# A change to a kernel

A Trainium2 kernel in Tile. Each change is traced through the code before it is run; then its result is given, and at the end why.

## The inputs

From the reference program:

~~~python
D_MODEL = 2048
BATCH = 1
SEQ = 256
DEPTH = 1
N_META = 16
D_MIX = 2 * D_MODEL
D_CONV = D_MIX // 2
CONV_GROUPS = 16
SHORT_CONV_W = 3
D_SSM = D_MIX - D_CONV
SSM_HEAD_DIM = 64
SSM_HEADS = D_SSM // SSM_HEAD_DIM
SSM_GROUPS = 8
SSM_HEADS_PER_GROUP = SSM_HEADS // SSM_GROUPS
SSM_STATE = 128
SSM_CONV_W = 4
CHUNK = 128
SSD_FRONT_PAD = CHUNK - N_META
D_XBC = D_SSM + 2 * SSM_GROUPS * SSM_STATE
D_IN_PROJ = 3 * D_CONV + D_SSM + D_XBC + SSM_HEADS
D_FF = 4 * D_MODEL
EPS = 1e-6
DT_MIN = 1e-3
DT_MAX = 1e-1
kernel_name = "hymba_shortconv_ssd_hybrid_layer"
_first_inputs = setup_inputs
_narrow_inputs = setup_inputs
~~~

The reference program's inputs, by name, type and shape:

~~~text
x: float32 [1, 256, 2048]
meta_tokens: float32 [16, 2048]
w_in: float32 [1, 2048, 12320]
short_conv_w: float32 [1, 3, 2048]
conv_norm_g: float32 [1, 2048]
ssm_conv_w: float32 [1, 4, 4096]
ssm_conv_b: float32 [1, 4096]
dt_bias: float32 [1, 32]
a_log: float32 [1, 32]
d_skip: float32 [1, 32]
ssm_norm_g: float32 [1, 2048]
w_out: float32 [1, 4096, 2048]
pre_mix_g: float32 [1, 2048]
post_mix_g: float32 [1, 2048]
pre_mlp_g: float32 [1, 2048]
post_mlp_g: float32 [1, 2048]
w_ff1: float32 [1, 2048, 8192]
w_ff2: float32 [1, 8192, 2048]
~~~

## The kernel

This version passes the check below. Parts that the changes do not touch are left out, as marked.

~~~python
from contextlib import ExitStack
import numpy as np
import concourse.bass as bass
import concourse.tile as tile
from concourse import mybir
from concourse._compat import with_exitstack
F32 = mybir.dt.float32
F32R = mybir.dt.float32r
AF = mybir.ActivationFunctionType
ALU = mybir.AluOpType
AX = mybir.AxisListType
P = 128
D = 2048
SEQ = 256
META = 16
T = SEQ + META
KD = D // P
DFF = 4 * D
NFF = DFF // P
NCONV = 16
TCARGS = dict(schedule_with_timeline_sim=True)
NGRP = 8
EPS = 1e-6
O_B, O_C, O_V, O_Z, O_X = 0, 2048, 4096, 6144, 8192
O_SB, O_SC, O_DT = 10240, 11264, 12288
V_G0, V_GCN, V_GSN, V_SCW, V_CW, V_CB, V_DSK, V_DTB, V_AL = (
    0, 16, 32, 48, 96, 224, 256, 272, 273)
NV = 274
C_ID, C_MASK, C_REP, C_SEL, C_M4, C_HOT, C_NS = (
    0, 128, 256, 384, 392, 396, 402)
NCST = 786
def bc(ap, axis, shape):
    return ap.unsqueeze(axis).broadcast_to(shape)
@with_exitstack
def hymba_layer(ctx: ExitStack, tc: tile.TileContext, ht, x, meta, vec, cst, g1, g2, g3,
                w_in, w_out, w_ff1, w_ff2, out):
    nc = tc.nc
    PSUM = bass.MemoryType.PSUM
    mm = nc.tensor.matmul
    tr = nc.tensor.transpose
    stt = nc.vector.scalar_tensor_tensor
    ts = nc.vector.tensor_scalar
    mul = nc.vector.tensor_mul
    act = nc.scalar.activation
    const = ctx.enter_context(tc.tile_pool(name="const", bufs=1))
    ring = ctx.enter_context(tc.tile_pool(name="ring", bufs=3))
    yctx = ctx.enter_context(ExitStack())
    nrm = yctx.enter_context(tc.tile_pool(name="nrm", bufs=1, side="right"))
    pm = ctx.enter_context(tc.tile_pool(name="pm", bufs=4, space=PSUM))
    pa = ctx.enter_context(tc.tile_pool(name="pa", bufs=3, space=PSUM))
    pn = ctx.enter_context(tc.tile_pool(name="pn", bufs=1, space=PSUM))
    def banks(i):
        if i % 2 == 0:
            return [pm.tile([P, 512], F32, tag="mm", name="mm") for _ in range(4)]
        return ([pa.tile([P, 512], F32, tag="aux", name="mm") for _ in range(3)]
                + [pn.tile([P, 512], F32, tag="n", name="mm")])
    def auxbank():
        return pa.tile([P, 512], F32, tag="aux", name="aux")
    def rsqrt(r, v, t):
        act(t, v, AF.Sqrt)
        nc.vector.reciprocal(r, t)
        stt(t, r, -0.5, v, op0=ALU.mult, op1=ALU.mult)
        mul(t, t, r)
        stt(r, t, 1.5, r, op0=ALU.add, op1=ALU.mult)
    aux, clock = [], [0]
    def later(delay, fn):
        aux.append((clock[0] + delay, fn))
    def chain(steps):
        if steps:
            (delay, fn), rest = steps[0], steps[1:]
            def run():
                fn()
                chain(rest)
            later(delay, run)
    def pump():
        clock[0] += 1
        due = [a for a in aux if a[0] <= clock[0]]
        if due:
            first = min(due, key=lambda a: a[0])
            aux.remove(first)
            first[1]()
    def drain():
        while aux:
            pump()
    def kp(w, k0, nk, c0, n):
        return w[k0 * P:(k0 + nk) * P, c0:c0 + n].rearrange("(k p) n -> p k n", p=P)
    groups = []
# ... lines 88 to 90 left out
    pieces = []
# ... lines 92 to 99 left out
    k_out = [2 * (8 * half + 2 * q + i) for q in range(4) for half in range(2) for i in range(2)]
    k_ff = list(range(0, NFF, 2))
    base_out = len(pieces)
    pieces += [(2, [(0, 1024, kp(w_out, k, 2, 1024 * h, 1024))]) for h in range(2) for k in k_out]
    base_ff1 = len(pieces)
    pieces += [(4, [(0, 512, kp(w_ff1, 4 * j, 4, 512 * n, 512))]) for n in range(16) for j in range(4)]
    base_ff2 = len(pieces)
    pieces += [(2, [(0, 1024, kp(w_ff2, k, 2, 1024 * h, 1024))]) for h in range(2) for k in k_ff]
    parts = {}
    def fetch(i):
        nk = pieces[i][0]
        got = []
        for t, d, n in (("raw", F32, 3), ("wh", F32R, 3), ("wl", F32R, 2)):
            if i == base_ff1 - 1 and t != "raw":
                pool, n = last, 1
            elif t == "wl" and i >= base_out + 2 and i % 3 == (1 if i < base_ff1 else 2):
                pool, n = wl3, 1
            else:
                pool = ring
            tile_ = pool.tile([P, 2048], d, tag=t, name=t, bufs=n)
            got.append(tile_.rearrange("p (k n) -> p k n", k=nk))
        return got
    def rows_in(i, raw, ks):
        for lo, hi, src in pieces[i][1]:
            nc.sync.dma_start(raw[:, ks, lo:hi], src[:, ks])
    def halve(raw, wh, wl, ks):
        nc.scalar.copy(wh[:, ks], raw[:, ks])
        nc.vector.tensor_sub(wl[:, ks], raw[:, ks], wh[:, ks])
    def load(i):
        if i >= len(pieces) or i in parts:
            return
        nk = pieces[i][0]
        raw, wh, wl = fetch(i)
        rows_in(i, raw, slice(0, nk))
        step = 1 if base_ff1 < i < base_ff1 + 3 else nk // 2
        for k in range(0, nk, step):
            halve(raw, wh, wl, slice(k, k + step))
        parts[i] = (wh, wl)
    def piece(i):
        for d in range(3):
            load(i + d)
        return parts[i]
    vec_sb = const.tile([P, NV], F32, name="vec_sb")
    cst_sb = const.tile([P, NCST], F32, name="cst_sb")
    ident = cst_sb[:, C_ID:C_ID + P]
    ones = const.tile([P, P], F32, name="ones")
    nc.vector.memset(ones, 1.0)
    nsel = nrm.tile([P, 6, 64], F32R, name="nsel")
    hot = nrm.tile([P, 6, P], F32R, name="hot")
    rhl = nrm.tile([P, SEQ], F32R, name="rhl")
    def vcol(i):
        return vec_sb[:, i:i + 1]
    ybuf = yctx.enter_context(tc.tile_pool(name="ybuf", bufs=1, side="right"))
    yt = [ybuf.tile([P, 2, SEQ], F32, tag=f"y{i}", name=f"y{i}") for i in range(16)]
    def scratch(tag, dtype=F32):
        t = nrm.tile([P, 2, SEQ], dtype, tag=tag, name=tag)
        return t.rearrange("p a b -> p (a b)")
    quarters = {}
    def sumsq(q, y2, rows):
# ... lines 159 to 165 left out
        def products():
            if q not in quarters:
                quarters[q] = [pn.tile([P, 512], F32, tag="n", name="nps"), 0]
            ps, n = quarters[q]
            for t, row in enumerate(rows):
                for s_ in (sqh, sql):
                    mm(ps[:64, :SEQ], lhsT=nsel[:, row], rhs=s_[:, t * SEQ:(t + 1) * SEQ],
                       start=(n == 0), stop=(n == 11))
                    n += 1
            quarters[q][1] = n
            if n == 12:
                norm_rows(q)
                chain([(8 if i == 0 else 1, lambda i=i: norm_apply(q, i)) for i in range(4)])
        later(5, products)
    def norm_rows(q):
        ps = quarters[q][0]
        v = scratch("nv")[:64, :SEQ]
        rt = scratch("nr")[:64]
        r, t = rt[:, :SEQ], rt[:, SEQ:]
        ts(v, ps[:64, :SEQ], EPS, None, op0=ALU.add)
        rsqrt(r, v, t)
        nc.vector.tensor_copy(rhl[:64], r)
        nc.vector.tensor_sub(rhl[32:64], r[32:64], rhl[32:64])
    def norm_apply(q, i):
        rb = auxbank()
        if i < 2:
            y2, gcol, slots = yt[2 * q + i], V_GCN + 4 * q + 2 * i, (2 * i, 2 * i + 1)
        else:
            y2, gcol, slots = yt[8 + 2 * q + i - 2], V_GSN + 4 * q + 2 * (i - 2), (2 + i,)
        for n, slot in enumerate(slots):
            mm(rb[:, n * SEQ:(n + 1) * SEQ], lhsT=hot[:, slot], rhs=rhl, start=True, stop=True)
        for t in range(2):
            n = t if i < 2 else 0
            stt(y2[:, t], y2[:, t], vcol(gcol + t), rb[:, n * SEQ:(n + 1) * SEQ],
                op0=ALU.mult, op1=ALU.mult)
    with ExitStack() as p1:
        xp = p1.enter_context(tc.tile_pool(name="xp", bufs=1, side="right"))
        sp = p1.enter_context(tc.tile_pool(name="sp", bufs=1))
        XH = [xp.tile([P, T], F32R, name=f"XH{k}") for k in range(KD)]
        XL = [xp.tile([P, T], F32R, name=f"XL{k}") for k in range(KD)]
        R0 = xp.tile([P, T], F32, name="R0")
        R0sq = xp.tile([P, T], F32, name="R0sq")
        dtt = xp.tile([P, 4, 32], F32, name="dtt")
        hlx = xp.tile([P, 2, P], F32, name="hlx")
        ah = xp.tile([P, 2, 4, P], F32R, name="ah")
        ecs = xp.tile([P, 2, 32], F32, name="ecs")
        carry = xp.tile([P, 32], F32, name="carry")
        xs0 = sp.tile([P, 2, T], F32, tag="xs", name="hs0", bufs=2)
        hs = [xs0[:, 0], xs0[:, 1]] + [yt[k].rearrange("p a b -> p (a b)")[:, :T] for k in range(2, KD)]
        wdt = sp.tile([P, 2, 256], F32, tag="xd", name="wdt").rearrange("p a b -> p (a b)")
        warm = xp.tile([P, 1], F32, name="warm")
        act(warm, ones[:, 0:1], AF.Square)
        nc.sync.dma_start(vec_sb, vec)
        nc.gpsimd.dma_start(cst_sb, cst)
        nc.gpsimd.dma_start(wdt.rearrange("p (k n) -> p k n", k=KD), kp(w_in, 0, KD, O_DT, 32))
        rq = xp.tile([P, 3, 3], F32, name="rq")
        def split_input(k):
            if k % 4 == 0:
                first.append(fetch(k // 4))
                parts[k // 4] = first[-1][1:]
            one = slice(k % 4, k % 4 + 1)
            nc.sync.dma_start(hs[k], ht[k * P:(k + 1) * P, :])
            rows_in(k // 4, first[-1][0], one)
            halve(*first[-1], one)
            act(XH[k], hs[k], AF.Copy, scale=vcol(V_G0 + k))
            stt(XL[k], hs[k], vcol(V_G0 + k), XH[k].bitcast(F32), op0=ALU.mult, op1=ALU.subtract)
        first = []
        def norm_input(k):
            xg = sp.tile([P, T], F32, tag="acc", name="xg", bufs=3)
            stt(xg, hs[k], vcol(V_G0 + k), R0, op0=ALU.mult, op1=ALU.mult)
            nc.scalar.copy(XH[k], xg)
            nc.vector.tensor_sub(XL[k], xg, XH[k])
        def input_norms():
            v, r, t = rq[:, 0], rq[:, 1], rq[:, 2]
            nc.vector.memset(v, 0.0)
            for i, (src, n) in enumerate(((meta, META), (x[:P], P), (x[P:], P))):
                xn = ring.tile([P, 2048], F32, tag="raw", name="xn")[:n]
                nc.sync.dma_start(xn, src)
                act(xn, xn, AF.Square, accum_out=v[:n, i:i + 1])
            ts(v, v, 1.0 / D, EPS, op0=ALU.mult, op1=ALU.add)
            rsqrt(r, v, t)
            dg = sp.tile([P, T], F32, tag="th", name="dg", bufs=2)
            ps = auxbank()
            for i, (lo, n) in enumerate(((0, META), (META, P), (META + P, P))):
                ts(dg[:n, lo:lo + n], ident[:n, :n], r[:n, i:i + 1], None, op0=ALU.mult)
                mm(ps[:, lo:lo + n], lhsT=ones[:n], rhs=dg[:n, lo:lo + n], start=True, stop=True)
            nc.scalar.copy(R0, ps[:, :T])
            act(R0sq, R0, AF.Square)
        def small(tag, dtype=F32):
            if tag not in ("e", "d", "sts"):
                return scratch(tag, dtype)
            shape = [P, 2, 256] if tag == "sts" else [P, 4, P]
            t = sp.tile(shape, dtype, tag=tag, name="dt_" + tag, bufs=2 if tag == "d" else 1)
            return t.rearrange("p a b -> p (a b)")
        dts = {}
        def dt_proj():
# ... lines 262 to 276 left out
            dts["dv"] = dv
        def dt_softplus(step):
            if step == 0:
                dts.update(zip(("e", "s", "q", "p", "dt"),
                               (small(n)[:32, :T] for n in ("sq", "nv", "nr", "e", "d"))))
            v, e, s_, q_, p_, dt_ = (dts[n] for n in ("dv", "e", "s", "q", "p", "dt"))
            if step == 0:
                stt(e, v, -1.0, v, op0=ALU.mult, op1=ALU.max)
                act(e, e, AF.Exp, scale=-1.0)
                ts(q_, e, 2.0, None, op0=ALU.add)
                nc.vector.reciprocal(q_, q_)
            elif step == 1:
                mul(s_, e, q_)
                mul(q_, s_, s_)
                ts(p_, q_, 1.0 / 15.0, None, op0=ALU.mult)
            elif step < 5:
                for n in ((13, 11), (9, 7), (5, 3))[step - 2]:
                    stt(p_, p_, 1.0 / n, q_, op0=ALU.add, op1=ALU.mult)
            else:
                stt(p_, p_, 1.0, s_, op0=ALU.add, op1=ALU.mult)
                ts(v, v, 0.0, None, op0=ALU.max)
                stt(dt_, p_, 2.0, v, op0=ALU.mult, op1=ALU.add)
        def dt_decay():
# ... lines 300 to 304 left out
            an = sp.tile([32, 1], F32, tag="an", name="an")
# ... lines 306 to 314 left out
            dl = sp.tile([32, 32], F32, tag="dl", name="dl")
            act(an, acs[:32, META + P - 1:META + P], AF.Exp)
            ts(dl, ident[:32, :32], an, None, op0=ALU.mult)
            dts.update(acs=acs, dd=dd, dl=dl)
        def dt_flip():
            dt_, dd = dts["dt"], dts["dd"]
            tq = auxbank()
# ... lines 322 to 333 left out
            nc.scalar.copy(carry, tq[:, 192:224])
        def dt_stack():
            acs = dts["acs"]
            rep = auxbank()
# ... lines 338 to 344 left out
            for c in range(2):
# ... lines 346 to 351 left out
                for lo, hi in ((64, 96), (96, 128)):
                    nc.vector.tensor_copy(ah[lo:hi, c], bc(m4[lo:hi], 2, [32, 4, P]))
        def dt_consts():
            ts(vec_sb[:, V_CW:V_DSK], vec_sb[:, V_CW:V_DSK], 0.5, None, op0=ALU.mult)
            nc.vector.tensor_copy(nsel.rearrange("p i m -> p (i m)"), cst_sb[:, C_NS:C_NS + 384])
            for i in range(6):
                nc.vector.tensor_copy(hot[:, i], cst_sb[:, C_HOT + i:C_HOT + i + 1].broadcast_to([P, P]))
            nc.vector.memset(rhl.bitcast(F32), 0.0)
        pers = p1.enter_context(tc.tile_pool(name="pers", bufs=1))
        xem, bmt = [], []
        for i in range(2):
            a = pers.tile([P, 256], F32, name=f"xem{i}")
            b = pers.tile([P, P], F32, name=f"bmt{i}")
# ... lines 365 to 368 left out
        def conv4(ps, ft, width, off, dst):
            n = off + width
            raw = sp.tile([P, T], F32, tag="ev", name="ev", bufs=2)
            nc.scalar.copy(raw[:, :n], ps)
            acc = sp.tile([P, T], F32, tag="acc", name="acc", bufs=3)[:, :width]
            th = sp.tile([P, T], F32, tag="th", name="th", bufs=2)[:, :width]
# ... lines 375 to 383 left out
        def silu2(dst, z):
            th = sp.tile([P, T], F32, tag="th", name="th", bufs=2)
            act(th[:, :SEQ], z, AF.Tanh, scale=0.5)
            stt(dst, th[:, :SEQ], 1.0, z, op0=ALU.add, op1=ALU.mult)
        def first_gate(g, t):
            mul(sz[g][:, t], sz[g][:, t], R0[:, META:])
            silu2(sz[g][:, t], sz[g][:, t])
        def heads(ap):
            return ap.rearrange("p (h d) -> p h d", h=4)
        def ssd(g, xs, bf, cf):
            xe, bm = xem[g % 2], bmt[g % 2]
            sel = cst_sb[:, C_SEL + g:C_SEL + g + 1]
            xd = sp.tile([P, 2, 256], F32, tag="xd", name="xd")
            xe1 = sp.tile([P, 256], F32, tag="xe1", name="xe1")
            b1 = sp.tile([P, P], F32, tag="b1", name="b1")
            cb = sp.tile([P, 2, P], F32, tag="cb", name="cb")
            sts = sp.tile([P, 2, 256], F32, tag="sts", name="sts")
            yk = sp.tile([P, 2, 256], F32, tag="e", name="yk")
            ds = []
            got = {}
            def dts_of(i, n):
                return bc(dtt[:n, i, 4 * g:4 * g + 4], 2, [n, 4, 64])
            def flip_x():
                t1 = auxbank()
                for c in range(2):
                    for t in range(2):
                        tr(t1[:, (2 * c + t) * P:(2 * c + t + 1) * P],
                           xs[:, t, META + P * c:META + P * (c + 1)], ident)
                for c in range(2):
                    mul(heads(xd[:, c]), heads(t1[:, c * 256:(c + 1) * 256]), dts_of(c, P))
                mul(heads(xe1), heads(t1[:, 0:256]), dts_of(2, P))
            def flip_b():
                t2 = auxbank()
                for t in range(2):
                    tr(t2[:META, t * P:(t + 1) * P], xs[:, t, :META], ident)
                tr(t2[:META, 256:384], bf[:, :META], ident)
                tr(t2[:, 384:512], bf[:, META:META + P], ident)
                mul(heads(xe[:META]), heads(t2[:META, 0:256]), dts_of(3, META))
                nc.scalar.copy(bm[:META], t2[:META, 256:384])
                nc.scalar.copy(b1, t2[:, 384:512])
            def c_times_b():
                cbp = auxbank()
                for c in range(2):
                    mm(cbp[:, c * P:(c + 1) * P], lhsT=bf[:, META + P * c:META + P * (c + 1)],
                       rhs=cf[:, P * c:P * (c + 1)], start=True, stop=True)
                mul(cb, cbp[:, :256].rearrange("p (a b) -> p a b", a=2),
                    bc(cst_sb[:, C_MASK:C_MASK + P], 1, [P, 2, P]))
            def states():
                s_ = auxbank()
                mm(s_[:, 0:256], lhsT=bm, rhs=xe, start=True, stop=True)
                mm(s_[:, 256:512], lhsT=b1, rhs=xe1, start=True, stop=True)
                nc.scalar.copy(sts[:, 0], s_[:, 0:256])
                mul(heads(sts[:, 1]), heads(sts[:, 0]), bc(carry[:, 4 * g:4 * g + 4], 2, [P, 4, 64]))
                nc.vector.tensor_add(sts[:, 1], sts[:, 1], s_[:, 256:512])
            def within(c):
                def run():
                    lg = sp.tile([P, P], F32R, tag="lg", name="lg", bufs=2)
                    ts(lg, hlx[:, c], sel, None, op0=ALU.mult)
                    def products():
                        pd = auxbank()
                        mm(pd, lhsT=lg, rhs=ah[:, c].rearrange("p r l -> p (r l)"), start=True, stop=True)
                        d_ = sp.tile([P, 4, P], F32, tag="d", name="d_", bufs=2)
                        df = d_.rearrange("p r l -> p (r l)")
                        ts(df, pd, 0.0, None, op0=ALU.min)
                        act(df, df, AF.Exp)
                        ds.append(d_)
                        mul(d_, d_, bc(cb[:, c], 1, [P, 4, P]))
                    later(1, products)
                return run
            def from_start():
                po = auxbank()
                for c in range(2):
                    mm(po[:, 256 * c:256 * (c + 1)], lhsT=cf[:, P * c:P * (c + 1)], rhs=sts[:, c],
                       start=True, stop=True)
                for c in range(2):
                    mul(heads(yk[:, c]), heads(po[:, 256 * c:256 * (c + 1)]),
                        bc(ecs[:, c, 4 * g:4 * g + 4], 2, [P, 4, 64]))
            def outputs(c):
                if c == 0:
                    got["y"] = auxbank()
                for t in range(2):
                    for j in range(2):
                        r = 2 * t + j
                        mm(got["y"][64 * j:64 * (j + 1), t * 256 + c * P:t * 256 + (c + 1) * P],
                           lhsT=xd[:, c, r * 64:(r + 1) * 64], rhs=ds[c][:, r], start=True, stop=True)
            def flip_y():
                yo = auxbank()
                for c in range(2):
                    for t in range(2):
                        tr(yo[:, t * 256 + c * P:t * 256 + (c + 1) * P], yk[:, c, t * P:(t + 1) * P], ident)
                y2 = yt[8 + g]
                nc.vector.tensor_add(y2, y2, yo.rearrange("p (t l) -> p t l", t=2))
                stt(y2, sz.pop(g), 0.5, y2, op0=ALU.mult, op1=ALU.mult)
            def gate():
                y2 = yt[8 + g]
                for t in range(2):
                    stt(y2[:, t], xs[:, t, META:], vcol(V_DSK + 2 * g + t),
                        got["y"][:, t * SEQ:(t + 1) * SEQ], op0=ALU.mult, op1=ALU.add)
            def norm():
                sumsq(g // 2, yt[8 + g], (4 + g % 2,))
            chain([(5, flip_x), (1, flip_b), (1, c_times_b), (1, within(0)),
                   (1, states), (1, within(1)), (1, from_start), (1, lambda: outputs(0)), (1, lambda: outputs(1)),
                   (0, gate), (1, flip_y), (1, norm)])
        def product(o, wh, wl, k, f, kk, lo):
            fs = slice(f * P, (f + 1) * P)
            mm(o, lhsT=wh[:, k, fs], rhs=XH[kk][:, lo:], start=(kk == 0), stop=False)
            mm(o, lhsT=wh[:, k, fs], rhs=XL[kk][:, lo:], start=False, stop=False)
            mm(o, lhsT=wl[:, k, fs], rhs=XH[kk][:, lo:], start=False, stop=(kk == KD - 1))
        t_lo = {"z": META, "b": META, "c": META - 2, "v": META - 2}
        for gi, (kind, idx) in enumerate(groups):
            raw_x = gi < 4
            ps = banks(0)
            if kind == "s":
                xs = sp.tile([P, 2, T], F32, tag="xs", name="xs", bufs=2)
                bf = sp.tile([P, T], F32, tag="bf", name="bf", bufs=2)
                cf = sp.tile([P, SEQ], F32, tag="cf", name="cf", bufs=2)
            elif kind == "z":
                for g in (2 * idx, 2 * idx + 1):
                    sz[g] = sp.tile([P, 2, SEQ], F32, tag="sz", name="sz", bufs=2)
            elif kind == "c":
                cs_t = sp.tile([P, 4, SEQ + 2], F32, tag="cs", name="cs_t")
            for j in range(4):
                if gi == 0:
                    for k in range(4 * (j + (j > 0)), min(4 * j + 8, KD)):
                        split_input(k)
                if gi > 0 or j == 3:
                    for d in range(3):
                        load(4 * gi + j + d)
                if gi == 1 and j == 1:
                    input_norms()
                wh, wl = parts[4 * gi + j]
                if gi == 4:
                    for k in range(4 * j, 4 * j + 4):
                        norm_input(k)
                if gi == 0:
                    for k in range(4):
                        for f in range(4):
                            product(ps[f][:, :SEQ], wh, wl, k, f, 4 * j + k, META)
                for f in range(4):
                    if kind == "s":
                        lo = 0 if f < 3 else META - 4
                    else:
                        lo = t_lo[kind]
                    o = ps[f][:, :T - lo]
                    for k in range(4 if gi else 0):
                        product(o, wh, wl, k, f, 4 * j + k, lo)
                    if j < 3:
                        pump()
                        continue
                    if kind == "s":
                        if f < 2:
                            conv4(o, 2 * idx + f, T, 0, xs[:, f])
                        elif f == 2:
                            conv4(o, 16 + idx, T, 0, bf)
                        else:
                            conv4(o, 24 + idx, SEQ, 4, cf)
                    elif kind == "z":
# ... lines 541 to 549 left out
                    elif kind == "v":
                        ft = 4 * idx + f
                        q = sp.tile([P, T], F32, tag="ev", name="q", bufs=2)[:, :SEQ + 2]
# ... lines 553 to 557 left out
                    else:
                        yy = yt[2 * idx + f // 2][:, f % 2]
                        mul(yy, yy, o)
                        if raw_x:
                            mul(yy, yy, R0[:, META:])
                        if f % 2:
                            later(1, lambda q=idx, i=f // 2: sumsq(q, yt[2 * q + i], (2 * i, 2 * i + 1)))
                    pump()
            if gi == 1:
                steps = [(1, lambda g=g, t=t: first_gate(g, t)) for g in range(2) for t in range(2)]
                steps += [(1, dt_proj)] + [(2 if i < 2 else 1, lambda i=i: dt_softplus(i)) for i in range(6)]
                chain(steps + [(1, dt_decay), (6, dt_stack), (1, dt_flip), (1, dt_consts)])
            if kind == "s":
                ssd(idx, xs, bf, cf)
    jit = ctx.enter_context(tc.tile_pool(name="jit", bufs=3))
    wl3 = ctx.enter_context(tc.tile_pool(name="wl3", bufs=1))
    left = ctx.enter_context(tc.tile_pool(name="left", bufs=1))
    def tok_stationary(base, korder, src, parity, dst, gain, ssq, tail, done, between):
        npc = len(korder)
        split = {}
        def prep(i):
            if i <= 2 * npc:
                load(base + i)
            if i >= 2 * npc or i in split:
                return
            yh = jit.tile([P, 2, SEQ], F32R, tag="jh", name="jh")
            yl = jit.tile([P, 2, SEQ], F32R, tag="jl", name="jl")
            s = src[korder[i % npc] // 2]
            nc.scalar.copy(yh, s)
            nc.vector.tensor_sub(yl, s, yh)
            split[i] = (yh, yl)
        def products(o, h, i, blk, nb):
            ns, bs = slice(512 * nb, 512 * (nb + 1)), slice(blk * P, (blk + 1) * P)
            wh, wl = parts[base + npc * h + i]
            yh, yl = split[npc * h + i]
            for k in range(2):
                first, last = i == 0 and k == 0, i == npc - 1 and k == 1
                mm(o, lhsT=yh[:, k, bs], rhs=wh[:, k, ns], start=first, stop=False)
                mm(o, lhsT=yh[:, k, bs], rhs=wl[:, k, ns], start=False, stop=False)
                mm(o, lhsT=yl[:, k, bs], rhs=wh[:, k, ns], start=False, stop=last)
        def leave(o, h, blk, nb):
            ns = slice(1024 * h + 512 * nb, 1024 * h + 512 * (nb + 1))
            square_sum(o, ssq[:, blk, 2 * h + nb:2 * h + nb + 1])
            if h == 1 and nb == 1:
                mean_square(ssq[:, blk])
            mul(dst[:, blk, ns], o, gain[:, ns])
        for h in range(2):
            four = banks(parity + h)
            ps = [four[:2], four[2:]]
            n = npc - tail if h == 1 else npc - 1
            for i in range(n):
                for d in range(3):
                    prep(npc * h + i + d)
                for blk in range(2):
                    for nb in range(2):
                        products(ps[blk][nb], h, i, blk, nb)
                        pump()
            for i in range(n, npc + (h == 0)):
                prep(npc * h + i)
            prep(npc * (h + 1))
            for blk in range(2):
                for nb in range(2):
                    for i in range(n, npc):
                        products(ps[blk][nb], h, i, blk, nb)
                        pump()
                        if h == 1:
                            between(blk, nb, i - n)
                    leave(ps[blk][nb], h, blk, nb)
                if h == 1:
                    done(blk)
    def square_sum(ap, total):
        junk = left.tile([P, 512], F32, tag="junk", name="junk")
        act(junk, ap, AF.Square, accum_out=total)
    def mean_square(sums):
        nc.vector.reduce_sum(rv[:, 0:1], sums, axis=AX.X)
        ts(rv[:, 0:1], rv[:, 0:1], 1.0 / D, EPS, op0=ALU.mult, op1=ALU.add)
    def rstd(dst):
        rsqrt(dst, rv[:, 0:1], rv[:, 1:2])
    hres = left.tile([P, 2, D], F32, name="hres")
    ssq = left.tile([P, 3, 2, 4], F32, name="ssq")
    rr = left.tile([P, 3, 2], F32, name="rr")
    rv = left.tile([P, 2], F32, name="rv")
    R2 = left.tile([P, SEQ], F32, name="R2")
    dg2 = left.tile([P, 2, P], F32, name="dg2")
    xpool = ExitStack()
    xr = xpool.enter_context(tc.tile_pool(name="xr", bufs=1))
    xt = [xr.tile([P, D], F32, name=f"xt{blk}") for blk in range(2)]
    last = xpool.enter_context(tc.tile_pool(name="last", bufs=1))
    gains = xpool.enter_context(tc.tile_pool(name="gains", bufs=1))
    g1t = gains.tile([P, D], F32, name="g1t")
    g2t = gains.tile([P, D], F32, name="g2t")
    for t, src in ((g1t, g1), (g2t, g2)):
        nc.scalar.dma_start(t, src.partition_broadcast(P).rearrange("p a b -> p (a b)"))
    for blk in range(2):
        nc.scalar.dma_start(xt[blk], x[blk * P:(blk + 1) * P, :])
    flips = {}
    def residual(blk):
        r = rr[:, 0, blk:blk + 1]
        rstd(r)
        for c in range(4):
            ns = slice(512 * c, 512 * (c + 1))
            stt(hres[:, blk, ns], hres[:, blk, ns], r, xt[blk][:, ns], op0=ALU.mult, op1=ALU.add)
            mul(xt[blk][:, ns], hres[:, blk, ns], g2t[:, ns])
    def flip(blk, c):
        tp = flips[blk][c]
        for k in range(4):
            tr(tp[:, k * P:(k + 1) * P], xt[blk][:, (4 * c + k) * P:(4 * c + k + 1) * P], ident)
    def between(blk, nb, i):
        if blk == 1 and nb == 1 and i < 2:
            if not flips:
                flips[0] = banks(0)
            flip(0, i)
    tok_stationary(base_out, k_out, yt, 0, hres, g1t, ssq[:, 0], 3, residual, between)
    drain()
    flip(0, 2)
    flip(0, 3)
    flips[1] = banks(1)
    xpool.close()
    yctx.close()
    h2pool = ExitStack()
    h2p = h2pool.enter_context(tc.tile_pool(name="h2p", bufs=1, reuse_waits="tile"))
    hbp = ctx.enter_context(tc.tile_pool(name="hbp", bufs=1, side="right"))
    hb = [hbp.tile([P, 2, SEQ], F32, tag=f"h{i}", name=f"h{i}") for i in range(NFF // 2)]
    H2 = {c: [h2p.tile([P, 4, SEQ], F32R, tag=f"h2{a}{c}", name=f"h2{a}{c}") for a in "hl"]
          for c in (2, 3, 0, 1)}
    for c in range(4):
        with tc.high_priority(offset=400 if c == 0 else 0):
            flip(1, c)
            for blk in range(2):
                bs = slice(blk * P, (blk + 1) * P)
                tp = flips[blk][c].rearrange("p (k t) -> p k t", k=4)
                hi, lo = H2[c]
                end_act = nc.scalar.copy(hi[:, :, bs], tp)
                end_dve = nc.vector.tensor_sub(lo[:, :, bs], tp, hi[:, :, bs])
        if c == 0:
            first_dve, first_act = end_dve, end_act
    def second_norm():
        for blk in range(2):
            for nb in range(4):
                square_sum(hres[:, blk, 512 * nb:512 * (nb + 1)], ssq[:, 1, blk, nb:nb + 1])
            mean_square(ssq[:, 1, blk])
            rstd(rr[:, 1, blk:blk + 1])
            ts(dg2[:, blk], ident, rr[:, 1, blk:blk + 1], None, op0=ALU.mult)
        def spread():
            r2p = auxbank()
            for blk in range(2):
                mm(r2p[:, blk * P:(blk + 1) * P], lhsT=ones, rhs=dg2[:, blk], start=True, stop=True)
            nc.scalar.copy(R2, r2p[:, :SEQ])
        later(3, spread)
    tpool = h2pool.enter_context(tc.tile_pool(name="tpool", bufs=2))
    for n in range(16):
        ps = banks(n)
        for j in range(4):
            if n == 0 and j == 0:
                with tc.issue_after(first_dve.ins), tc.issue_after(first_act.ins):
                    piece(base_ff1)
            wh, wl = piece(base_ff1 + 4 * n + j)
            for f in range(4):
                fs = slice(f * P, (f + 1) * P)
                o = ps[f][:, :SEQ]
                for k in range(4):
                    kk = 4 * j + k
                    hh, hl = (t[:, k] for t in H2[j])
                    mm(o, lhsT=wh[:, k, fs], rhs=hh, start=(kk == 0), stop=False)
                    mm(o, lhsT=wh[:, k, fs], rhs=hl, start=False, stop=False)
                    mm(o, lhsT=wl[:, k, fs], rhs=hh, start=False, stop=(kk == KD - 1))
                pump()
                if j == 3:
                    ft = 4 * n + f
                    t_ = tpool.tile([P, SEQ], F32, tag="t", name="t_")
                    stt(t_, o, 0.0, R2, op0=ALU.max, op1=ALU.mult)
                    act(hb[ft // 2][:, ft % 2], t_, AF.Square)
            if n == 0 and j == 1:
                with tc.issue_after(end_act.ins):
                    second_norm()
    h2pool.close()
    fr = ctx.enter_context(tc.tile_pool(name="fr", bufs=1))
    fg = fr.tile([P, 2, D], F32, name="fg")
    g3t = fr.tile([P, D], F32, name="g3t")
    nc.scalar.dma_start(g3t, g3.partition_broadcast(P).rearrange("p a b -> p (a b)"))
    def result(blk):
        r = rr[:, 2, blk:blk + 1]
        rstd(r)
        for nb in range(4):
            ns = slice(512 * nb, 512 * (nb + 1))
            stt(fg[:, blk, ns], fg[:, blk, ns], r, hres[:, blk, ns], op0=ALU.mult, op1=ALU.add)
            nc.sync.dma_start(out[blk * P:(blk + 1) * P, ns], fg[:, blk, ns])
    tok_stationary(base_ff2, k_ff, hb, 0, fg, g3t, ssq[:, 2], 2, result, lambda *a: None)
def _constants():
    c = np.zeros((P, NCST), np.float32)
    p = np.arange(P)
    c[p, C_ID + p] = 1.0
    c[:, C_MASK:C_MASK + P] = np.where(p[None, :] >= p[:, None], 1.0, 0.0)
    c[p % 32, C_REP + p] = 1.0
    for g in range(NGRP):
        c[:, C_SEL + g] = (p % 32) // 4 == g
    for r in range(4):
        c[:, C_M4 + r] = (p % 32) % 4 == r
    for i in range(6):
        c[:, C_HOT + i] = (p % 32 == i) & (p < 64)
        for m in (i, 32 + i):
            c[:, C_NS + 64 * i + m] = 1.0 / 128 if i < 4 else 1.0 / 256
    return c
def kernel(**inputs):
    import concourse.bacc as bacc
    from concourse.bass_utils import run_bass_kernel_spmd
    a = {k: np.asarray(v) for k, v in inputs.items()}
    def cols(v):
        return np.asarray(v).reshape(-1, P).T
    vec = np.concatenate([
        cols(a["pre_mix_g"][0]), cols(a["conv_norm_g"][0]),
        cols(a["ssm_norm_g"][0]),
        *[cols(a["short_conv_w"][0, k]) for k in range(3)],
        *[cols(a["ssm_conv_w"][0, k]) for k in range(4)],
        cols(a["ssm_conv_b"][0]),
        cols(np.repeat(a["d_skip"][0], 64)),
        np.tile(a["dt_bias"][0], 4)[:, None], np.tile(a["a_log"][0], 4)[:, None],
    ], axis=1)
    arrays = {
        "ht": np.ascontiguousarray(np.concatenate([a["meta_tokens"], a["x"][0]], axis=0).T),
        "x": np.ascontiguousarray(a["x"][0]),
        "meta": np.ascontiguousarray(a["meta_tokens"]),
        "vec": np.ascontiguousarray(vec),
        "cst": _constants(),
        "g1": np.ascontiguousarray(a["post_mix_g"]),
        "g2": np.ascontiguousarray(a["pre_mlp_g"]),
        "g3": np.ascontiguousarray(a["post_mlp_g"]),
        "w_in": np.ascontiguousarray(a["w_in"][0]),
        "w_out": np.ascontiguousarray(a["w_out"][0]),
        "w_ff1": np.ascontiguousarray(a["w_ff1"][0]),
        "w_ff2": np.ascontiguousarray(a["w_ff2"][0]),
    }
    nc = bacc.Bacc("TRN2", target_bir_lowering=False, num_devices=1)
    args = [nc.dram_tensor(n, v.shape, F32, kind="ExternalInput").ap() for n, v in arrays.items()]
    args.append(nc.dram_tensor("out", (SEQ, D), F32, kind="ExternalOutput").ap())
    with tile.TileContext(nc, **TCARGS) as tc:
        hymba_layer(tc, *args)
    r = run_bass_kernel_spmd(nc, [arrays], core_ids=[0])
    return r.results[0]["out"].reshape(1, SEQ, D)
~~~

## The check

Each version is built for the chip and then run in the instruction-level simulator with its race detector on. The run must end, and the outputs must be finite and agree with the reference within bounds. A version can fail by a data race, a semaphore race, a deadlock, NaN or inf, wrong values, a read of memory that it has not written, or a refusal by the build. The simulator fills memory that was never written with NaN and refuses most reads of bytes that still belong to an earlier tile. Tile gives a tile its slot at its first write; tiles of one tag take their slots in the order in which the code first writes them, while other ready work may be reordered; a deadlock over slots is found when the kernel is built.

## Change 1, to the kernel above

~~~diff
--- before.py
+++ after.py
@@ -1,4 +1,4 @@
-from contextlib import ExitStack
+from contextlib import ExitStack, nullcontext
 import numpy as np
 import concourse.bass as bass
 import concourse.tile as tile
@@ -18,21 +18,23 @@
 DFF = 4 * D
 NFF = DFF // P
 NCONV = 16
+TAIL = 3
+FL = {(1,0,2):(0,1),(1,1,0):(2,3)}
 TCARGS = dict(schedule_with_timeline_sim=True)
 NGRP = 8
 EPS = 1e-6
 O_B, O_C, O_V, O_Z, O_X = 0, 2048, 4096, 6144, 8192
 O_SB, O_SC, O_DT = 10240, 11264, 12288
-V_G0, V_GCN, V_GSN, V_SCW, V_CW, V_CB, V_DSK, V_DTB, V_AL = (
-    0, 16, 32, 48, 96, 224, 256, 272, 273)
-NV = 274
+V_G0, V_GCN, V_GSN, V_SCW, V_CW, V_CB, V_DSK, V_DTB, V_AL, V_G2 = (
+    0, 16, 32, 48, 96, 224, 256, 272, 273, 274)
+NV = 290
 C_ID, C_MASK, C_REP, C_SEL, C_M4, C_HOT, C_NS = (
     0, 128, 256, 384, 392, 396, 402)
 NCST = 786
 def bc(ap, axis, shape):
     return ap.unsqueeze(axis).broadcast_to(shape)
 @with_exitstack
-def hymba_layer(ctx: ExitStack, tc: tile.TileContext, ht, x, meta, vec, cst, g1, g2, g3,
+def hymba_layer(ctx: ExitStack, tc: tile.TileContext, ht, x, meta, vec, cst, g1, g3,
                 w_in, w_out, w_ff1, w_ff2, out):
     nc = tc.nc
     PSUM = bass.MemoryType.PSUM
@@ -56,11 +58,15 @@
                 + [pn.tile([P, 512], F32, tag="n", name="mm")])
     def auxbank():
         return pa.tile([P, 512], F32, tag="aux", name="aux")
-    def rsqrt(r, v, t):
+    def rsqrt(r, v, t, u, meanwhile=None):
         act(t, v, AF.Sqrt)
+        if meanwhile:
+            meanwhile()
+        else:
+            ts(u, v, -0.5, None, op0=ALU.mult)
         nc.vector.reciprocal(r, t)
-        stt(t, r, -0.5, v, op0=ALU.mult, op1=ALU.mult)
-        mul(t, t, r)
+        mul(t, r, r)
+        mul(t, t, u)
         stt(r, t, 1.5, r, op0=ALU.add, op1=ALU.mult)
     aux, clock = [], [0]
     def later(delay, fn):
@@ -128,12 +134,16 @@
     def load(i):
         if i >= len(pieces) or i in parts:
             return
-        nk = pieces[i][0]
+        nk, ff1 = pieces[i][0], base_ff1 <= i < base_ff2
         raw, wh, wl = fetch(i)
         rows_in(i, raw, slice(0, nk))
-        step = 1 if base_ff1 < i < base_ff1 + 3 else nk // 2
-        for k in range(0, nk, step):
-            halve(raw, wh, wl, slice(k, k + step))
+        for k in range(0, nk, 1 if ff1 else nk // 2):
+            if ff1:
+                g = vcol(V_G2 + (i - base_ff1) % 4 * 4 + k)
+                act(wh[:, k], raw[:, k], AF.Copy, scale=g)
+                stt(wl[:, k], raw[:, k], g, wh[:, k].bitcast(F32), op0=ALU.mult, op1=ALU.subtract)
+            else:
+                halve(raw, wh, wl, slice(k, k + nk // 2))
         parts[i] = (wh, wl)
     def piece(i):
         for d in range(3):
@@ -183,7 +193,7 @@
         rt = scratch("nr")[:64]
         r, t = rt[:, :SEQ], rt[:, SEQ:]
         ts(v, ps[:64, :SEQ], EPS, None, op0=ALU.add)
-        rsqrt(r, v, t)
+        rsqrt(r, v, t, v)
         nc.vector.tensor_copy(rhl[:64], r)
         nc.vector.tensor_sub(rhl[32:64], r[32:64], rhl[32:64])
     def norm_apply(q, i):
@@ -215,9 +225,7 @@
         wdt = sp.tile([P, 2, 256], F32, tag="xd", name="wdt").rearrange("p a b -> p (a b)")
         warm = xp.tile([P, 1], F32, name="warm")
         act(warm, ones[:, 0:1], AF.Square)
-        nc.sync.dma_start(vec_sb, vec)
-        nc.gpsimd.dma_start(cst_sb, cst)
-        nc.gpsimd.dma_start(wdt.rearrange("p (k n) -> p k n", k=KD), kp(w_in, 0, KD, O_DT, 32))
+        nc.sync.dma_start(vec_sb[:, :V_GCN], vec[:, :V_GCN])
         rq = xp.tile([P, 3, 3], F32, name="rq")
         def split_input(k):
             if k % 4 == 0:
@@ -229,6 +237,9 @@
             halve(*first[-1], one)
             act(XH[k], hs[k], AF.Copy, scale=vcol(V_G0 + k))
             stt(XL[k], hs[k], vcol(V_G0 + k), XH[k].bitcast(F32), op0=ALU.mult, op1=ALU.subtract)
+            if k == 8:
+                nc.sync.dma_start(vec_sb[:, V_GCN:], vec[:, V_GCN:])
+                nc.sync.dma_start(cst_sb, cst)
         first = []
         def norm_input(k):
             xg = sp.tile([P, T], F32, tag="acc", name="xg", bufs=3)
@@ -243,7 +254,7 @@
                 nc.sync.dma_start(xn, src)
                 act(xn, xn, AF.Square, accum_out=v[:n, i:i + 1])
             ts(v, v, 1.0 / D, EPS, op0=ALU.mult, op1=ALU.add)
-            rsqrt(r, v, t)
+            rsqrt(r, v, t, v)
             dg = sp.tile([P, T], F32, tag="th", name="dg", bufs=2)
             ps = auxbank()
             for i, (lo, n) in enumerate(((0, META), (META, P), (META + P, P))):
@@ -511,11 +522,13 @@
                         load(4 * gi + j + d)
                 if gi == 1 and j == 1:
                     input_norms()
+                    nc.sync.dma_start(wdt.rearrange("p (k n) -> p k n", k=KD), kp(w_in, 0, KD, O_DT, 32))
                 wh, wl = parts[4 * gi + j]
                 if gi == 4:
                     for k in range(4 * j, 4 * j + 4):
                         norm_input(k)
-                if gi == 0:
+                fmajor = gi > 0 or j == 3
+                if not fmajor:
                     for k in range(4):
                         for f in range(4):
                             product(ps[f][:, :SEQ], wh, wl, k, f, 4 * j + k, META)
@@ -525,7 +538,7 @@
                     else:
                         lo = t_lo[kind]
                     o = ps[f][:, :T - lo]
-                    for k in range(4 if gi else 0):
+                    for k in range(4 if fmajor else 0):
                         product(o, wh, wl, k, f, 4 * j + k, lo)
                     if j < 3:
                         pump()
@@ -566,13 +579,13 @@
             if gi == 1:
                 steps = [(1, lambda g=g, t=t: first_gate(g, t)) for g in range(2) for t in range(2)]
                 steps += [(1, dt_proj)] + [(2 if i < 2 else 1, lambda i=i: dt_softplus(i)) for i in range(6)]
-                chain(steps + [(1, dt_decay), (6, dt_stack), (1, dt_flip), (1, dt_consts)])
+                chain(steps + [(1, dt_decay), (20, dt_stack), (1, dt_flip), (1, dt_consts)])
             if kind == "s":
                 ssd(idx, xs, bf, cf)
     jit = ctx.enter_context(tc.tile_pool(name="jit", bufs=3))
     wl3 = ctx.enter_context(tc.tile_pool(name="wl3", bufs=1))
     left = ctx.enter_context(tc.tile_pool(name="left", bufs=1))
-    def tok_stationary(base, korder, src, parity, dst, gain, ssq, tail, done, between):
+    def tok_stationary(base, korder, src, parity, dst, gain, ssq, r, tail, done, between, late=None):
         npc = len(korder)
         split = {}
         def prep(i):
@@ -596,11 +609,21 @@
                 mm(o, lhsT=yh[:, k, bs], rhs=wl[:, k, ns], start=False, stop=False)
                 mm(o, lhsT=yl[:, k, bs], rhs=wh[:, k, ns], start=False, stop=last)
         def leave(o, h, blk, nb):
-            ns = slice(1024 * h + 512 * nb, 1024 * h + 512 * (nb + 1))
-            square_sum(o, ssq[:, blk, 2 * h + nb:2 * h + nb + 1])
-            if h == 1 and nb == 1:
-                mean_square(ssq[:, blk])
-            mul(dst[:, blk, ns], o, gain[:, ns])
+            i = 2 * h + nb
+            ns = slice(512 * i, 512 * (i + 1))
+            square_sum(o, ssq[:, blk, i:i + 1])
+            v, u = rv[:, blk, 0:1], rv[:, blk, 2:3]
+            if i < 3:
+                mul(dst[:, blk, ns], o, gain[:, ns])
+            if i == 2:
+                mean_square(v, ssq[:, blk, :3])
+                ts(u, v, -0.5, None, op0=ALU.mult)
+            if i == 3:
+                stt(v, ssq[:, blk, 3:], 1.0 / D, v, op0=ALU.mult, op1=ALU.add)
+                stt(u, ssq[:, blk, 3:], -0.5 / D, u, op0=ALU.mult, op1=ALU.add)
+                def last_gain():
+                    mul(dst[:, blk, ns], o, gain[:, ns])
+                rstd(r[:, blk:blk + 1], blk, (lambda: late.append(last_gain)) if late == [blk] else last_gain)
         for h in range(2):
             four = banks(parity + h)
             ps = [four[:2], four[2:]]
@@ -615,28 +638,29 @@
             for i in range(n, npc + (h == 0)):
                 prep(npc * h + i)
             prep(npc * (h + 1))
+            behind = None
             for blk in range(2):
                 for nb in range(2):
                     for i in range(n, npc):
-                        products(ps[blk][nb], h, i, blk, nb)
+                        with tc.issue_after(behind.ins) if behind else nullcontext():
+                            products(ps[blk][nb], h, i, blk, nb)
                         pump()
-                        if h == 1:
-                            between(blk, nb, i - n)
+                        behind = between(blk, nb, i - n) if h == 1 else None
                     leave(ps[blk][nb], h, blk, nb)
                 if h == 1:
                     done(blk)
     def square_sum(ap, total):
         junk = left.tile([P, 512], F32, tag="junk", name="junk")
         act(junk, ap, AF.Square, accum_out=total)
-    def mean_square(sums):
-        nc.vector.reduce_sum(rv[:, 0:1], sums, axis=AX.X)
-        ts(rv[:, 0:1], rv[:, 0:1], 1.0 / D, EPS, op0=ALU.mult, op1=ALU.add)
-    def rstd(dst):
-        rsqrt(dst, rv[:, 0:1], rv[:, 1:2])
+    def mean_square(v, sums):
+        nc.vector.reduce_sum(v, sums, axis=AX.X)
+        ts(v, v, 1.0 / D, EPS, op0=ALU.mult, op1=ALU.add)
+    def rstd(dst, blk, meanwhile=None):
+        rsqrt(dst, *(rv[:, blk, i:i + 1] for i in range(3)), meanwhile)
     hres = left.tile([P, 2, D], F32, name="hres")
     ssq = left.tile([P, 3, 2, 4], F32, name="ssq")
     rr = left.tile([P, 3, 2], F32, name="rr")
-    rv = left.tile([P, 2], F32, name="rv")
+    rv = left.tile([P, 2, 3], F32, name="rv")
     R2 = left.tile([P, SEQ], F32, name="R2")
     dg2 = left.tile([P, 2, P], F32, name="dg2")
     xpool = ExitStack()
@@ -645,58 +669,65 @@
     last = xpool.enter_context(tc.tile_pool(name="last", bufs=1))
     gains = xpool.enter_context(tc.tile_pool(name="gains", bufs=1))
     g1t = gains.tile([P, D], F32, name="g1t")
-    g2t = gains.tile([P, D], F32, name="g2t")
-    for t, src in ((g1t, g1), (g2t, g2)):
-        nc.scalar.dma_start(t, src.partition_broadcast(P).rearrange("p a b -> p (a b)"))
+    nc.scalar.dma_start(g1t, g1.partition_broadcast(P).rearrange("p a b -> p (a b)"))
     for blk in range(2):
         nc.scalar.dma_start(xt[blk], x[blk * P:(blk + 1) * P, :])
-    flips = {}
-    def residual(blk):
+    flips, H2 = {}, {}
+    h2pool = ExitStack()
+    def residual(blk, cs=range(4)):
         r = rr[:, 0, blk:blk + 1]
-        rstd(r)
+        for c in cs:
+            step = P if (blk, c) == (1, 0) else 512
+            for lo in range(512 * c, 512 * (c + 1), step):
+                ns = slice(lo, lo + step)
+                end = stt(hres[:, blk, ns], hres[:, blk, ns], r, xt[blk][:, ns], op0=ALU.mult, op1=ALU.add)
+        return end
+    def flip(blk, c):
+        tp = flips[blk][c].rearrange("p (k t) -> p k t", k=4)
+        bs = slice(blk * P, (blk + 1) * P)
+        hi, lo = (H2[c][:, :, i, bs] for i in range(2))
+        for k in range(4):
+            flips["last"] = tr(tp[:, k], hres[:, blk, (4 * c + k) * P:(4 * c + k + 1) * P], ident)
+        step = 1 if (blk, c) == (1, 0) else 4
+        for k in range(0, 4, step):
+            ks = slice(k, k + step)
+            end_act = nc.scalar.copy(hi[:, ks], tp[:, ks])
+            end_dve = nc.vector.tensor_sub(lo[:, ks], tp[:, ks], hi[:, ks])
+        return end_act, end_dve
+    def open_h2():
+        yctx.close()
+        h2p = h2pool.enter_context(tc.tile_pool(name="h2p", bufs=1, side="right", reuse_waits="tile"))
         for c in range(4):
-            ns = slice(512 * c, 512 * (c + 1))
-            stt(hres[:, blk, ns], hres[:, blk, ns], r, xt[blk][:, ns], op0=ALU.mult, op1=ALU.add)
-            mul(xt[blk][:, ns], hres[:, blk, ns], g2t[:, ns])
-    def flip(blk, c):
-        tp = flips[blk][c]
-        for k in range(4):
-            tr(tp[:, k * P:(k + 1) * P], xt[blk][:, (4 * c + k) * P:(4 * c + k + 1) * P], ident)
+            H2[c] = h2p.tile([P, 4, 2, SEQ], F32R, tag=f"h2{c}", name=f"h2{c}")
+        flips[0] = banks(0)
     def between(blk, nb, i):
-        if blk == 1 and nb == 1 and i < 2:
+        for c in FL.get((blk, nb, i), ()):
             if not flips:
-                flips[0] = banks(0)
-            flip(0, i)
-    tok_stationary(base_out, k_out, yt, 0, hres, g1t, ssq[:, 0], 3, residual, between)
+                open_h2()
+            flip(0, c)
+        return flips.pop("last", None)
+    late = [1]
+    tok_stationary(base_out, k_out, yt, 0, hres, g1t, ssq[:, 0], rr[:, 0], TAIL,
+                   lambda blk: blk or residual(blk), between, late)
     drain()
-    flip(0, 2)
-    flip(0, 3)
     flips[1] = banks(1)
-    xpool.close()
-    yctx.close()
-    h2pool = ExitStack()
-    h2p = h2pool.enter_context(tc.tile_pool(name="h2p", bufs=1, reuse_waits="tile"))
-    hbp = ctx.enter_context(tc.tile_pool(name="hbp", bufs=1, side="right"))
-    hb = [hbp.tile([P, 2, SEQ], F32, tag=f"h{i}", name=f"h{i}") for i in range(NFF // 2)]
-    H2 = {c: [h2p.tile([P, 4, SEQ], F32R, tag=f"h2{a}{c}", name=f"h2{a}{c}") for a in "hl"]
-          for c in (2, 3, 0, 1)}
     for c in range(4):
-        with tc.high_priority(offset=400 if c == 0 else 0):
-            flip(1, c)
-            for blk in range(2):
-                bs = slice(blk * P, (blk + 1) * P)
-                tp = flips[blk][c].rearrange("p (k t) -> p k t", k=4)
-                hi, lo = H2[c]
-                end_act = nc.scalar.copy(hi[:, :, bs], tp)
-                end_dve = nc.vector.tensor_sub(lo[:, :, bs], tp, hi[:, :, bs])
+        if c == 3:
+            with tc.issue_after(first_dve.ins):
+                late[1]()
+        end = residual(1, (c,))
+        end_act, end_dve = flip(1, c)
         if c == 0:
             first_dve, first_act = end_dve, end_act
+    xpool.close()
+    hbp = ctx.enter_context(tc.tile_pool(name="hbp", bufs=1, reuse_waits="tile"))
+    hb = [hbp.tile([P, 2, SEQ], F32, tag=f"h{i}", name=f"h{i}") for i in range(NFF // 2)]
     def second_norm():
         for blk in range(2):
             for nb in range(4):
                 square_sum(hres[:, blk, 512 * nb:512 * (nb + 1)], ssq[:, 1, blk, nb:nb + 1])
-            mean_square(ssq[:, 1, blk])
-            rstd(rr[:, 1, blk:blk + 1])
+            mean_square(rv[:, blk, 0:1], ssq[:, 1, blk])
+            rstd(rr[:, 1, blk:blk + 1], blk)
             ts(dg2[:, blk], ident, rr[:, 1, blk:blk + 1], None, op0=ALU.mult)
         def spread():
             r2p = auxbank()
@@ -704,7 +735,7 @@
                 mm(r2p[:, blk * P:(blk + 1) * P], lhsT=ones, rhs=dg2[:, blk], start=True, stop=True)
             nc.scalar.copy(R2, r2p[:, :SEQ])
         later(3, spread)
-    tpool = h2pool.enter_context(tc.tile_pool(name="tpool", bufs=2))
+    tpool = ctx.enter_context(tc.tile_pool(name="tpool", bufs=2))
     for n in range(16):
         ps = banks(n)
         for j in range(4):
@@ -714,35 +745,35 @@
             wh, wl = piece(base_ff1 + 4 * n + j)
             for f in range(4):
                 fs = slice(f * P, (f + 1) * P)
-                o = ps[f][:, :SEQ]
+                o = ps[f]
                 for k in range(4):
                     kk = 4 * j + k
-                    hh, hl = (t[:, k] for t in H2[j])
-                    mm(o, lhsT=wh[:, k, fs], rhs=hh, start=(kk == 0), stop=False)
-                    mm(o, lhsT=wh[:, k, fs], rhs=hl, start=False, stop=False)
-                    mm(o, lhsT=wl[:, k, fs], rhs=hh, start=False, stop=(kk == KD - 1))
+                    both = H2[j][:, k].rearrange("p i t -> p (i t)")
+                    mm(o, lhsT=wh[:, k, fs], rhs=both, start=(kk == 0), stop=False)
+                    mm(o[:, :SEQ], lhsT=wl[:, k, fs], rhs=both[:, :SEQ], start=False, stop=(kk == KD - 1))
                 pump()
                 if j == 3:
                     ft = 4 * n + f
                     t_ = tpool.tile([P, SEQ], F32, tag="t", name="t_")
-                    stt(t_, o, 0.0, R2, op0=ALU.max, op1=ALU.mult)
+                    nc.scalar.copy(t_, o[:, SEQ:])
+                    nc.vector.tensor_add(t_, t_, o[:, :SEQ])
+                    stt(t_, t_, 0.0, R2, op0=ALU.max, op1=ALU.mult)
                     act(hb[ft // 2][:, ft % 2], t_, AF.Square)
             if n == 0 and j == 1:
                 with tc.issue_after(end_act.ins):
                     second_norm()
     h2pool.close()
-    fr = ctx.enter_context(tc.tile_pool(name="fr", bufs=1))
+    fr = ctx.enter_context(tc.tile_pool(name="fr", bufs=1, side="right"))
     fg = fr.tile([P, 2, D], F32, name="fg")
     g3t = fr.tile([P, D], F32, name="g3t")
     nc.scalar.dma_start(g3t, g3.partition_broadcast(P).rearrange("p a b -> p (a b)"))
     def result(blk):
         r = rr[:, 2, blk:blk + 1]
-        rstd(r)
         for nb in range(4):
             ns = slice(512 * nb, 512 * (nb + 1))
             stt(fg[:, blk, ns], fg[:, blk, ns], r, hres[:, blk, ns], op0=ALU.mult, op1=ALU.add)
             nc.sync.dma_start(out[blk * P:(blk + 1) * P, ns], fg[:, blk, ns])
-    tok_stationary(base_ff2, k_ff, hb, 0, fg, g3t, ssq[:, 2], 2, result, lambda *a: None)
+    tok_stationary(base_ff2, k_ff, hb, 0, fg, g3t, ssq[:, 2], rr[:, 2], 2, result, lambda *a: None)
 def _constants():
     c = np.zeros((P, NCST), np.float32)
     p = np.arange(P)
@@ -772,6 +803,7 @@
         cols(a["ssm_conv_b"][0]),
         cols(np.repeat(a["d_skip"][0], 64)),
         np.tile(a["dt_bias"][0], 4)[:, None], np.tile(a["a_log"][0], 4)[:, None],
+        cols(a["pre_mlp_g"][0]),
     ], axis=1)
     arrays = {
         "ht": np.ascontiguousarray(np.concatenate([a["meta_tokens"], a["x"][0]], axis=0).T),
@@ -780,7 +812,6 @@
         "vec": np.ascontiguousarray(vec),
         "cst": _constants(),
         "g1": np.ascontiguousarray(a["post_mix_g"]),
-        "g2": np.ascontiguousarray(a["pre_mlp_g"]),
         "g3": np.ascontiguousarray(a["post_mlp_g"]),
         "w_in": np.ascontiguousarray(a["w_in"][0]),
         "w_out": np.ascontiguousarray(a["w_out"][0]),
~~~

### Trace

**Step 1. The diff in order.**
- Header: adds `nullcontext`, `TAIL`, `FL`, `V_G2`; `NV` grows to 290; argument `g2` goes, from signature and array list alike.
- `rsqrt`: gains operand `u` and a `meanwhile` hook; touches `r`, `t`, `u`.
- `load`: ff1 pieces are scaled by a `vec_sb` column.
- Start: `vec_sb` loaded in two DMAs, `cst_sb` at `k == 8`, `wdt` (tag `xd`) at `gi == 1`.
- `gi == 0`, `j == 3` becomes f-major.
- The dt chain: the delay before `dt_stack` goes from 6 to 20.
- `leave`: running mean square in `rv[P,2,3]`, gain multiply deferred through `late`.
- `residual`, `flip`, `open_h2`, `between`: transposes read `hres`; `H2` tiles become `[P,4,2,SEQ]`.
- ff1: one 512-column product on hi and lo, sum of halves at the end.
- Pool sides change for `h2p`, `hbp`, `fr`, `tpool`.

**Step 2. `rsqrt` with `u = v`.** Does `ts(u, v, -0.5)` destroy `v` too early? `act(t, v, AF.Sqrt)` reads it first, and Tile orders the overwrite behind that read. Then r·r·(−0.5v) is the old product, and `norm_rows` and `input_norms` do not read `v` again. In `leave`, `u` comes from the i == 2 and i == 3 lines before `rstd`: −0.5·(S/D + EPS) matches `v`.

**Step 3. Moved constant loads.** `split_input` needs columns 0..15, and `vec_sb[:, :V_GCN]` supplies them. `ident` is first needed in `input_norms` at gi 1, after the `k == 8` DMA. `V_G2` is columns 274..289, and the appended `cols(pre_mlp_g)` has 16 columns, so `NV` of 290 agrees. `wdt` is written at gi 1, j 1 and `dt_proj` is pumped in gi 2: written under that name before its use.

**Step 4. Group order, from printed lines.** `groups` is left out, but printed lines pin the first four. At `gi == 0`, `product(ps[f][:, :SEQ], ..., META)` fits only `z` or `b`. `b` does `mul(yy, yy, o)`, reading a `yy` written earlier, so gi 0 is `z`. The branch `if raw_x: mul(yy, yy, R0[:, META:])` with `raw_x = gi < 4` puts a `b` group at gi 3 or sooner. With `c` and `v` ahead of it, that is gi 3.

**Step 5. The delay of 20, by hand.** Let clock 0 be the end of gi 1, where the chain is queued; each group pumps 16 times, and each pump runs at most one function.
- `first_gate`: 1, 2, 3, 4. `dt_proj`: 5. `dt_softplus`: 7, 9, 10, 11, 12, 13. `dt_decay`: 14.
- Before the change: `dt_stack` 20, `dt_flip` 21, `dt_consts` 22.
- After: `dt_stack` due 34, `dt_flip` 35, `dt_consts` 36 at the earliest.

Does anything need the results of `dt_consts` before 36? It is the only printed writer of `nsel`: `nc.vector.tensor_copy(nsel.rearrange(...), cst_sb[:, C_NS:C_NS + 384])`. It also fills `hot` and clears `rhl`.

**Step 6. The first reader of `nsel`.** gi 2 covers pumps 1..16 and gi 3 covers 17..32. In gi 3, j = 3 starts after pump 28.
- f = 0: pump 29.
- f = 1: `later(1, lambda ...: sumsq(...))` at clock 29, due 30; pump 30 runs `sumsq`, whose printed end is `later(5, products)`: due 35.
- f = 2: pump 31.
- f = 3: second `sumsq` queued at 31, runs at 32; its `products` is due 37.

In gi 4: pump 33 has nothing due on these lists, and pump 34 runs `dt_stack`, which queues `dt_flip` for 35. At pump 35 both `products` and `dt_flip` are due at 35. `min(due, key=lambda a: a[0])` takes the first in the list on a tie, and `products` was appended at 30. So `products` runs at 35, `dt_flip` at 36, and `dt_consts` becomes due at 37. At 37 the second `products`, appended at 32, wins the tie again. `dt_consts` runs at 38.

Thus `mm(ps[:64, :SEQ], lhsT=nsel[:, row], rhs=s_[...])` is issued at 35 and 37, before the only write of `nsel`, at 38. Even without the tie rule, 35 lies before the earliest possible 36. A `b` group earlier than gi 3 would make it worse.

**Step 7. Could something close this?** Could Tile reorder the copy ahead of the matmul? Dependencies follow the traced order, so a later write is ordered after the earlier read, as a WAR. Does another line write `nsel`? It is declared by `nrm.tile([P, 6, 64], F32R, name="nsel")` with no memset; the left-out lines of `sumsq` stand before `products` and held no such need when the copy came at 22. A further left-out aux task in that window could only delay functions; it would not move `dt_consts` ahead, since that is queued only after `dt_flip` has run. No line closes the suspicion: the stationary operand is never-written SBUF.

**Step 8. Remaining places, briefly.**
- `conv4` of an s group comes at gi 4, j 3 or later (pump 45 on), so the halved `V_CW` is ready. `ssd` starts still later.
- `late == [blk]` holds for blk 1 only; `late[1]()` runs before `residual(1, (3,))`, and the `n` bank it reads is next written by `flip(1, 3)`, after it.
- `flip(0, c)` at (1, 0, 2) follows `done(0)`, so `hres[:, 0]` is complete. `open_h2` closes `yctx` after all `prep` calls for the pass have been traced.
- ff1: `mm(o, ..., rhs=both, start=(kk == 0))` covers a whole 512-column bank, and the `wl` product adds only to the first half. The Trainium skill's PSUM page allows one bank of 512 fp32 columns per matmul; the bits for both halves are set by that first matmul. The sum reads one PSUM input per VectorE instruction, which is legal.

**Step 9. Weighing.** The certain fault is the read of `nsel` by the first norm products at pump 35, before `dt_consts` at 38; it follows from clock arithmetic on every schedule. The simulator's fill would make the sums NaN, but the read of unwritten bytes itself is met first. The forecast is a failure as a read of memory never written. The left-out group list is the only reservation, and the printed lines narrow it well.

Verdict before the run: it reads memory that it has not written, or goes out of bounds (chance of passing: 12 in 100).

### Result

The version read memory that it had not written, or went out of bounds.

~~~text
RuntimeError: Attempt to read data for sbuf tensor nsel_77 (id: 9) accessed memory that's uninitialized
~~~

## Trying a fix

Step 6 found this fault: the message's uninitialized `nsel_77` is the `lhsT=nsel[:, row]` read at pump 35, with `dt_consts` only at 38. The repair must write it before 35; delay 13 gives pumps 27, 28, 29, also before `sumsq` may reuse scratch at 30.

~~~diff
--- before.py
+++ after.py
@@ -580,5 +580,5 @@
                 steps = [(1, lambda g=g, t=t: first_gate(g, t)) for g in range(2) for t in range(2)]
                 steps += [(1, dt_proj)] + [(2 if i < 2 else 1, lambda i=i: dt_softplus(i)) for i in range(6)]
-                chain(steps + [(1, dt_decay), (20, dt_stack), (1, dt_flip), (1, dt_consts)])
+                chain(steps + [(1, dt_decay), (13, dt_stack), (1, dt_flip), (1, dt_consts)])
             if kind == "s":
                 ssd(idx, xs, bf, cf)
~~~

With `dt_decay` at 14, `dt_stack` runs at 27, still seven pumps later than originally, and `dt_consts` at 29, six pumps before the first norm products. `nsel`, `hot` and `rhl` are therefore written before any printed reader. A second fault hidden by this early stop is the main risk: the mixed 512- and 256-column accumulation, the moved pools, or the deferred gain. Their traced order and space look sound, so a pass is likelier. Chance of passing: 82 in 100.

The patched version passed the check.

The pass confirms that writing `nsel` at pump 29 is early enough, and that no second fault was hidden behind the first; the patched version was not run on a chip. It cures the fault, but gives up seven of the fourteen pumps that the change added before `dt_stack`. The clause on scratch that `sumsq` may reuse is a guess at left-out lines. No other printed place shows the same slip.

## Why change 1 failed

Tile's dependencies follow the traced order, so a write traced after a read cannot supply it. Before the change the delay 6 put `dt_consts` at pump 22, ahead of the first norm products, and nothing else protected these lines.

A chip would be harmed too (not run): by the code, the first sums of squares use whatever bytes `nsel` holds as the selector, and those sums set the norm scale.

The trace in hindsight. The forecast was right, and by the real cause. Steps 5 and 6 decided it. One detail of step 1 is false: `tpool` does not change its side; the diff only moves it from `h2pool` to `ctx`, which has no bearing on this fault.

Step 4's "With `c` and `v` ahead of it, that is gi 3" rested on the left-out group list, as did step 8's placing of the first s group at gi 4. Step 7 assumed that the left-out lines of `sumsq` do not write `nsel`. The result settles that last doubt: nothing had written the bytes read. The message does not print the pump, so gi 3 stays likely. The trace named no second fault, and the patched version showed none.

To carry over. When a delay in a chain of deferred functions is lengthened, recount in pumps when every later link runs, and compare each buffer it initialises with that buffer's first reader, ties included.
